# A change to a kernel

A Trainium2 kernel in Tile. Each change is traced through the code before it is run; then its result is given, and at the end why.

## The inputs

From the reference program:

~~~python
D_MODEL = 2048
BATCH = 1
SEQ = 512
DEPTH = 1
RMS_EPS = 1e-6
PLE_DIM = 256
SSD_HEAD_DIM = 64
SSD_INNER = D_MODEL
SSD_HEADS = SSD_INNER // SSD_HEAD_DIM
SSD_GROUPS = 4
SSD_STATE = 128
SSD_BC = SSD_GROUPS * SSD_STATE
SSD_CHUNK = 256
CONV_K = 4
CONV_CH = SSD_INNER + 2 * SSD_BC
POOL_WINDOWS = (2, 4, 8, 16)
POOL_WIDTH = D_MODEL
POOL_GROUPS = len(POOL_WINDOWS)
POOL_GROUP_W = POOL_WIDTH // POOL_GROUPS
ATTN_PATTERNS = ((128, 1), (512, 4), (2048, 16))
ATTN_HEAD_DIM = 128
ATTN_HEADS_PER_GROUP = 4
ATTN_HEADS = ATTN_HEADS_PER_GROUP * len(ATTN_PATTERNS)
ATTN_QKV_W = ATTN_HEADS * ATTN_HEAD_DIM
ATTN_OUT = ATTN_HEADS_PER_GROUP * ATTN_HEAD_DIM
ATTN_BLOCK = 128
N_BRANCHES = 3
IN_SIZES = (SSD_INNER, CONV_CH, SSD_HEADS,
            POOL_WIDTH, POOL_WIDTH,
            ATTN_QKV_W, ATTN_QKV_W, ATTN_QKV_W,
            ATTN_OUT,
            N_BRANCHES * D_MODEL)
N_IN = sum(IN_SIZES)
IN_SPLITS = tuple(int(s) for s in np.cumsum(IN_SIZES)[:-1])
~~~

The reference program's inputs, by name, type and shape:

~~~text
x: float32 [1, 512, 2048]
p: float32 [1, 1, 512, 256]
norm_g: float32 [1, 2048]
w_in: float32 [1, 2048, 20512]
conv_w: float32 [1, 4, 3072]
conv_b: float32 [1, 3072]
dt_bias: float32 [1, 32]
a_log: float32 [1, 32]
d_skip: float32 [1, 32]
ssd_norm_g: float32 [1, 2048]
w_br_ssd: float32 [1, 2048, 2048]
pool_w: float32 [1, 4, 512, 512]
pool_scale: float32 [1, 2048]
w_br_pool: float32 [1, 2048, 2048]
q_norm_g: float32 [1, 128]
k_norm_g: float32 [1, 128]
w_br_attn: float32 [1, 512, 2048]
w_out: float32 [1, 2048, 2048]
ple_norm_g: float32 [1, 2048]
w_ple_gate: float32 [1, 2048, 2048]
w_ple_proj: float32 [1, 256, 2048]
~~~

## The kernel

This version passes the check below. Parts that the changes do not touch are left out, as marked.

~~~python
from collections import deque
from contextlib import ExitStack
import concourse.bass as bass
import concourse.tile as tile
from concourse import mybir
from concourse.masks import make_identity
from concourse._compat import with_exitstack
F32 = mybir.dt.float32
F32R = mybir.dt.float32r
AF = mybir.ActivationFunctionType
ALU = mybir.AluOpType
AX = mybir.AxisListType
PSUM = bass.MemoryType.PSUM
DRAM = bass.MemoryType.DRAM
L = 512
D = 2048
NT = 52
EPS = 1e-6
NEG = -3e38
SCALE = 128.0 ** -0.5
Z_SSD, XBC, BM, CM, DT = 0, 2048, 4096, 4608, 5120
U_POOL, Z_POOL, QO, KO, VO, Z_ATT, GATES = 5152, 7200, 9248, 10784, 12320, 13856, 14368
# ... lines 23 to 25 left out
def hybrid_kernel(ctx: ExitStack, tc: tile.TileContext, x, p, norm_g, w_in, conv_w, conv_b, dt_bias, a_log,
# ... lines 27 to 29 left out
    V, A, G, PE = nc.vector, nc.scalar, nc.gpsimd, nc.tensor
    x, out = x[0], out[0]
    p, w_in, conv_w = p[0, 0], w_in[0], conv_w[0]
    w_br_ssd, pool_w, w_br_pool, w_br_attn = w_br_ssd[0], pool_w[0], w_br_pool[0], w_br_attn[0]
    w_out, w_ple_gate, w_ple_proj = w_out[0], w_ple_gate[0], w_ple_proj[0]
    const = ctx.enter_context(tc.tile_pool(name="const", bufs=1))
    big = ctx.enter_context(tc.tile_pool(name="big", bufs=2))
    wp = ctx.enter_context(tc.tile_pool(name="wp", bufs=3))
    psum = ctx.enter_context(tc.tile_pool(name="psum", bufs=3, space=PSUM))
    dram = ctx.enter_context(tc.tile_pool(name="dram", bufs=1, space=DRAM))
    held = {"stack": ctx.enter_context(ExitStack())}
    held["tp"] = held["stack"].enter_context(tc.tile_pool(name="tp", bufs=NT))
    def swap(name, as_=None):
        held["stack"].close()
        held["stack"] = ctx.enter_context(ExitStack())
        if name == "tp":
            held["tp"] = held["stack"].enter_context(tc.tile_pool(name="tq", bufs=NT))
        else:
            held["sp"] = held["stack"].enter_context(tc.tile_pool(name="sp", bufs=1))
    ctx.enter_context(tc.manual_schedule())
    def T(name="t", dtype=F32):
        return held["tp"].tile([128, L], dtype, name=name, tag="t")
    def PS():
        return psum.tile([128, L], F32, name="ps", tag="s", bufs=2)
    def PG():
# ... lines 55 to 61 stand in the diff
            try:
                next(q[0])
                return
            except StopIteration:
                q.popleft()
    def tick():
# ... lines 68 to 75 stand in the diff
            yield
    plan, raws, parts = [], {}, {}
    state = {"dma": 0, "split": 0}
    EARLY = 6
    def load(n):
        while state["dma"] <= n and state["dma"] < len(plan):
            if callable(plan[state["dma"]]):
                if "sp" not in held:
                    return
                plan[state["dma"]]("load")
            else:
                src, k, c = plan[state["dma"]]
                t = wp.tile([128, k, c], F32, name="raw", tag="raw", bufs=3)
                nc.sync.dma_start(out=t, in_=src.rearrange("(k p) c -> p k c", p=128))
                raws[state["dma"]] = t
            state["dma"] += 1
    def split(n):
        while state["split"] <= n and state["split"] < len(plan):
            i = state["split"]
            if callable(plan[i]) and "sp" not in held:
# ... lines 96 to 101 stand in the diff
                _, k, c = plan[i]
            if c == 32:
                hl = wp.tile([128, k, 2 * c], F32R, name="hi", tag="hi")
                A.copy(hl[:, :, 0:c], r)
                V.tensor_sub(hl[:, :, c:], r, hl[:, :, 0:c].bitcast(F32))
                parts[i] = hl
            else:
# ... lines 109 to 114 stand in the diff
                plan[i]("done")
            state["split"] += 1
            load(i + 3)
    jobs = []
    def product(ps, lh, ll, rh, rl, first, last):
        PE.matmul(ps, lhsT=lh, rhs=rh, start=first, stop=False)
        PE.matmul(ps, lhsT=lh, rhs=rl, start=False, stop=False)
        PE.matmul(ps, lhsT=ll, rhs=rh, start=False, stop=last)
    def job_a(w, c0, kn, xk, evac, pre=None, post=None):
        es = []
        for e in range(kn // 2):
            plan.append((w[e * 256:(e + 1) * 256, c0:c0 + L], 2, L))
            es.append(len(plan) - 1)
        def run():
            ps = {}
            for e, idx in enumerate(es):
                split(idx + (1 if idx < 4 else 2))
                hi, lo = parts.pop(idx)
                for t in range(4):
                    if e == 0:
                        ps[t] = PG()
                    for k in range(2):
                        kt = 2 * e + k
                        xh, xl = xk(kt, t)
                        product(ps[t], xh, xl, hi[:, k], lo[:, k], kt == 0, kt == kn - 1)
                if e == len(es) - 1:
                    for t in range(4):
                        evac(t, ps[t])
                    if post:
                        post()
                tick()
        jobs.append((pre, run))
    def job_b(w, c0, kn, xk, evac, pre=None, post=None, tiles=2):
        es = []
        for e in range(kn // 4):
            plan.append((w[e * 512:(e + 1) * 512, c0:c0 + tiles * 128], 4, tiles * 128))
            es.append(len(plan) - 1)
        def run():
            ps = {}
            for e, idx in enumerate(es):
                split(idx + 2)
                hi, lo = parts.pop(idx)
                for n in range(tiles):
                    if e == 0:
                        ps[n] = PG()
                    for k in range(4):
                        kt = 4 * e + k
                        xh, xl = xk(kt)
                        product(ps[n], hi[:, k, rows(n)], lo[:, k, rows(n)], xh, xl, kt == 0, kt == kn - 1)
                if e == len(es) - 1:
                    for n in range(tiles):
                        evac(n, ps[n])
                    if post:
                        post()
                tick()
        jobs.append((pre, run))
    def hook(f):
        jobs.append((f, lambda: None))
# ... lines 173 to 180 left out
    def make_left():
        sp = held["sp"]
        for n in ("S1", "S2", "S3", "S4"):
            SC[n] = tuple(sp.tile([128, 8, 256], F32R, name=n + "hl"[i], tag=n + "hl"[i]) for i in range(2))
        def part(i, name):
            return HT[i][:, 8 * (name[2] == "2") + q0:8 * (name[2] == "2") + q0 + 4,
                         256 * (name[1] == "2"):256 * (name[1] == "2") + 256].bitcast(F32)
        for q0 in (0, 4):
# ... lines 189 to 205 stand in the diff
            r = e * 256 + (1024 if n in "cd" else 0)
            c = c0 + (L if n in "bd" else 0)
            return w_in[r:r + 256, c:c + L].rearrange("(k p) c -> p k c", p=128)
        def fetch(n, e, small):
            if small:
                t = held["sp"].tile([128, 2, L], F32, name="rs", tag="rs", bufs=2)
            else:
                t = wp.tile([128, 2, L], F32, name="raw", tag="raw", bufs=3)
# ... lines 214 to 246 stand in the diff
        passes.append([(entry("a", e, (("a", False),)), entry("T2", e, (("b", True), ("d", False))),
                        entry("T3", e, ())) for e in range(4)])
# ... lines 249 to 277 stand in the diff
        def run():
            for es, names in zip(passes, lefts):
                for e in range(4):
                    for idx, name in zip(es[e], names):
                        split(idx + 2)
                        hi, lo = parts.pop(idx)
                        if e == 0:
                            ps[name] = ps.pop("L11") if name == "L12" else [PG(), PG()]
                        for t in range(2):
                            for k in range(2):
                                kt = 2 * e + k
                                xh, xl = left(name, kt, t)
                                first, last = e == 0 and k == 0 and name != "L12", e == 3 and k == 1
# ... lines 291 to 297 left out
    ident = const.tile([128, 128], F32, name="ident")
    make_identity(nc, ident)
    cols = const.tile([128, 188], F32, name="cols")
    SG, PSC, PLG, CB, QK, CW, DSK = 0, 16, 32, 48, 72, 76, 172
# ... lines 302 to 308 left out
    ss16, rt16 = sm(16), sm(16)
    ss16b, rt16b = sm(16), sm(16)
    scr16, scr16b = sm(16), sm(16)
    def rsqrt(dst, src, tmp, inv_n):
        V.tensor_scalar(src, src, inv_n, EPS, op0=ALU.mult, op1=ALU.add)
# ... lines 314 to 319 left out
    def split_to(hi, lo, src):
        A.copy(hi, src)
        V.tensor_sub(lo, src, hi.bitcast(F32))
    def split_scaled(hi, lo, ps, col):
        A.activation(hi, ps, AF.Identity, scale=col)
        V.scalar_tensor_tensor(lo, ps, col, hi.bitcast(F32), op0=ALU.mult, op1=ALU.subtract)
# ... lines 326 to 341 left out
    def load_columns():
        va, vb = T("va"), T("vb")
        V.memset(va[0:80, 0:128], 0.0)
        for o, ap, n in ((SG, ssd_norm_g, 16), (PSC, pool_scale, 16), (PLG, ple_norm_g, 16), (CB, conv_b, 24),
                         (QK, q_norm_g, 1), (QK + 1, k_norm_g, 1)):
            G.dma_start(out=va[o:o + n, 0:128], in_=ap[0].rearrange("(r c) -> r c", c=128))
        G.dma_start(out=vb[0:96, 0:128], in_=conv_w.rearrange("k (r c) -> (k r) c", c=128))
# ... lines 349 to 356 stand in the diff
        V.tensor_copy(cols[:, 0:76], ps[:, 0:76])
        V.tensor_copy(cols[:, CW:CW + 96], ps[:, 128:224])
        V.tensor_mul(cols[:, QK + 2:QK + 3], cols[:, QK:QK + 1], cols[:, QK + 1:QK + 2])
    def col(o):
        return cols[:, o:o + 1]
# ... lines 362 to 368 stand in the diff
            PE.matmul(ps[:, 0:128], lhsT=ident, rhs=ident, start=True, stop=True)
    def start():
        grow = T("grow")
        nc.sync.dma_start(out=grow[0:4], in_=norm_g.rearrange("o (r c) -> (o r) c", c=L))
        pt = load_p()
        load(0)
# ... lines 375 to 385 left out
        for kt in range(2):
            ps = PS()
            for t in range(4):
                c = (t % 2) * 256 + kt * 128
                PE.transpose(ps[:, rows(t)], pt[t // 2][:, c:c + 128], ident)
            pT[kt] = T("ph", F32R), T("pl", F32R)
            split_to(*pT[kt], ps)
        split(0)
        g_rows(0)
        g_rows(1)
        for j in range(2, 4):
# ... lines 397 to 402 stand in the diff
            A.activation(sq, xt[t][j], AF.Square, accum_out=ss16[:, 4 * t + j:4 * t + j + 1])
    def x_scale(t):
        V.tensor_reduce(rt16b[:, t:t + 1], ss16[:, 4 * t:4 * t + 4], axis=AX.X, op=ALU.add)
        rsqrt(rt16[:, t:t + 1], rt16b[:, t:t + 1], scr16[:, t:t + 1], 1.0 / D)
        for j in range(4):
            if j >= 2:
                G.tensor_scalar(xt[t][j], xt[t][j], rt16[:, t:t + 1], 1.0, op0=ALU.mult, op1=ALU.mult)
# ... lines 410 to 437 left out
    def hk(kt):
        return HT[0][:, kt], HT[1][:, kt]
    def hkt(kt, t):
        return HT[0][:, kt, rows(t)], HT[1][:, kt, rows(t)]
    def ple_evac(j):
        def f(t, ps):
            o = T("ple")
            if t % 4:
                V.tensor_copy(o, ps)
            else:
                A.copy(o, ps)
            nc.sync.dma_start(out=ple_d[rows(t), j * L:(j + 1) * L], in_=o)
        return f
    hook(start)
    hook(lambda: (x_sq(0), split(1), x_scale(0), x_sq(1)))
    hook(lambda: tasks.append(x_norm()))
# ... lines 454 to 478 stand in the diff
        m = T("mask")
        masks["t"] = m
        G.memset(m, 0.0)
        G.affine_select(out=m[:, 0:128], in_=m[:, 0:128], compare_op=ALU.is_ge, fill=NEG, base=0,
                        pattern=[[1, 128]], channel_multiplier=-1)
        G.affine_select(out=m[:, 128:256], in_=m[:, 128:256], compare_op=ALU.is_ge, fill=NEG, base=0,
                        pattern=[[-1, 128]], channel_multiplier=1)
        G.affine_select(out=m[:, 256:384], in_=m[:, 256:384], compare_op=ALU.is_ge, fill=NEG, base=0,
                        pattern=[[-1, 128]], channel_multiplier=1)
        v = m[:, 384:388]
        V.tensor_reduce(v, ident.rearrange("q (a c) -> q c a", c=4), axis=AX.X, op=ALU.max)
# ... lines 490 to 503 stand in the diff
            qv = raw[t].rearrange("q (h d) -> q h d", h=4)
            V.tensor_mul(qv, qv, rt[:, 4 * t:4 * t + 4][:, :, None].to_broadcast([128, 4, 128]))
        yield
        yield
        r = DIL[gi]
        for h in range(4):
            ps = PS()
# ... lines 511 to 517 left out
            if is_k:
                A.activation(ov, iv, AF.Identity, scale=col(QK + 2))
            else:
                A.copy(ov, iv)
# ... lines 522 to 529 stand in the diff
            oo[gi, h] = T("o")
        for b in range(4):
            wide = gi == 0 and b > 0
            kw = 256 if wide else 128
            nh = L // kw
            k0 = (b - 1) * 128 if wide else b * 128
# ... lines 536 to 543 left out
            for z in range(4 // nh):
# ... lines 545 to 550 left out
                ev = e.rearrange("q (h k) -> q h k", h=nh)
# ... lines 552 to 556 left out
            for z in range(4 // nh):
                for hh in range(nh):
                    c = 4 * b + z * nh + hh
                    ev = es[z][:, hh * kw:(hh + 1) * kw]
# ... lines 561 to 581 left out
            for h in range(4):
                if gi == 0:
                    ov, iv = oo[gi, h][:, rows(b)], ps[:, rows(h)]
                else:
                    ov, iv = oo[gi, h].rearrange("q (i r) -> q r i", r=4)[:, b], ps[:, rows(h)]
                if h % 2:
                    V.tensor_copy(ov, iv)
# ... lines 589 to 596 stand in the diff
    st_more = const.tile([128, 64], F32, name="st_more")
# ... lines 598 to 635 stand in the diff
        for gi in range(3):
            r = DIL[gi]
            for s in range(2):
                ps = PS()
                for b in range(4):
                    PE.transpose(ps[0:4, rows(b)], stat[gi][s][:, 4 * b:4 * b + 4], ident)
                o = T("st")
# ... lines 643 to 652 left out
        for gi in range(3):
# ... lines 654 to 658 left out
        V.tensor_add(z[0:4], z[0:4], rw[1, 1][0:4])
        V.tensor_add(z[0:4], z[0:4], rw[2, 1][0:4])
        for i in range(4):
            V.reciprocal(z[0:4, rows(i)], z[0:4, rows(i)])
            yield
        for gi in range(3):
            V.tensor_mul(rw[gi, 0][0:4], rw[gi, 0][0:4], z[0:4])
# ... lines 666 to 696 stand in the diff
    def dt_prep():
        d0 = T("dt0")
        dts["bias"], dts["a"] = d0[:, 0:32], d0[:, 32:64]
        dts["d0"] = d0
        for o, ap in ((0, dt_bias), (32, a_log)):
            nc.sync.dma_start(out=d0[:, o:o + 32], in_=row_bcast(ap, 32))
        A.activation(dts["a"], dts["a"], AF.Exp)
        c = T("tri")
        dts["c"] = c
        G.memset(c, 1.0)
# ... lines 707 to 718 stand in the diff
        dec, etot, t1, t2 = (d2[:, rows(i)] for i in range(4))
        t3, t4 = d0[:, rows(1)], d0[:, rows(2)]
        dts.update(dt=dt, acum=acum, ea=ea, dec=dec, etot=etot)
        yield
        yield
        ps = PS()
        for c in range(4):
            PE.transpose(ps[:, c * 64:c * 64 + 64], o[0:64, rows(c)], ident[0:64, 0:64])
        cv = lambda a: a.rearrange("q (c h) -> q c h", c=4)
        bc = lambda a: a[:, None, :].to_broadcast([128, 4, 32])
        pv = ps[:, 0:256].rearrange("q (c s h) -> q c s h", c=4, s=2)
        V.tensor_tensor(cv(t1), pv[:, :, 0], bc(dts["bias"]), op=ALU.add)
        V.tensor_tensor(cv(t1), pv[:, :, 1], cv(t1), op=ALU.add)
        V.scalar_tensor_tensor(t2, t1, -1.0, t1, op0=ALU.mult, op1=ALU.max)
        A.activation(t2, t2, AF.Exp, scale=-1.0)
        yield
        V.tensor_scalar(t3, t2, 2.0, None, op0=ALU.add)
# ... lines 736 to 743 left out
        V.scalar_tensor_tensor(t4, t4, 1.0, t2, op0=ALU.add, op1=ALU.mult)
        V.tensor_scalar(t1, t1, 0.0, None, op0=ALU.max)
        V.scalar_tensor_tensor(dt, t4, 2.0, t1, op0=ALU.mult, op1=ALU.add)
# ... lines 747 to 749 left out
        ps = PS()
# ... lines 751 to 759 left out
        ps = PS()
        PE.transpose(ps[:, 0:128], acum, ident)
        PE.transpose(ps[:, 128:256], ea, ident)
        V.tensor_copy(t1, ps[:, 0:128])
        V.tensor_copy(t2, ps[:, 128:256])
# ... lines 765 to 772 stand in the diff
            for c in range(4):
                PE.transpose(ps[:, rows(c)], bt[:, rows(c)], ident)
            btok[j] = T("btok")
            A.copy(btok[j], ps)
            ps = PS()
            for c in range(4):
                PE.matmul(ps[:, rows(c)], lhsT=bt[:, rows(c)], rhs=ct[:, rows(c)], start=True, stop=True)
            cbm[j] = T("cbm")
            V.tensor_mul(cbm[j].rearrange("q (c l) -> q c l", c=4), ps.rearrange("q (c l) -> q c l", c=4),
                         dts["tri"][:, None, :].to_broadcast([128, 4, 128]))
            yield
# ... lines 784 to 800 left out
    def ssd_core(j, t0):
# ... lines 802 to 805 left out
        st = {}
# ... lines 807 to 829 left out
        for c in range(4):
# ... lines 831 to 863 left out
            for k in range(4):
                o = conv[4 * j + k][:, rows(c)]
                V.scalar_tensor_tensor(o, o, col(DSK + 4 * j + k), y[:, rows(k)], op0=ALU.mult, op1=ALU.add)
# ... lines 867 to 981 stand in the diff
        def u_evac(i):
            def f(n, ps):
                u[2 * i + n] = T("u")
                A.copy(u[2 * i + n], ps)
# ... lines 986 to 1004 left out
        def zp_evac(i):
            def f(n, ps):
                zp[2 * i + n] = T("zp")
                A.activation(zp[2 * i + n], ps, AF.Silu)
            return f
        def lin_evac(i):
            def f(n, ps):
# ... lines 1012 to 1038 stand in the diff
                MT[n] = big.tile([128, 16, L], F32R, name="m" + n, tag="H")
        yield
        for k in range(4):
            kt = 4 * j + k
            ps = PS()
            for t in range(4):
                PE.transpose(ps[:, rows(t)], m[t, j][:, rows(k)], ident)
            A.copy(MT["h"][:, kt], ps)
# ... lines 1047 to 1053 stand in the diff
        for t in range(4):
            xn[t, j] = T("xn")
            nc.sync.dma_start(out=xn[t, j], in_=x[rows(t), j * L:(j + 1) * L])
    def wo_evac(j):
        def f(t, ps):
            V.tensor_add(xn[t, j], xn[t, j], ps)
            sq = T("sq")
            A.activation(sq, xn[t, j], AF.Square, accum_out=ss16[:, 4 * t + j:4 * t + j + 1])
# ... lines 1062 to 1076 left out
    for j in range(4):
        job_a(w_out, j * L, 16, lambda kt, t: (MT["h"][:, kt, rows(t)], MT["l"][:, kt, rows(t)]), wo_evac(j),
              pre=lambda j=j: load_x(j), post=lambda j=j: tasks.append(xn_task(j)))
# ... lines 1080 to 1084 left out
    def gate_evac(j):
        def f(t, ps):
            last = j == 3 and t in (1, 3)
            n = 2 if j == 3 and t == 3 else 1
            w = L // n
            s = T("sg") if last else ps
            eng = G if j == 3 and t == 1 else V
            for i in range(n):
                c = slice(i * w, (i + 1) * w)
                A.activation(s[:, c], ps[:, c], AF.Sigmoid, scale=rt16[:, t:t + 1])
                eng.tensor_tensor(ple[t][:, c], s[:, c], ple[t][:, c], op=ALU.mult)
                eng.tensor_tensor(xn[t, j][:, c], xn[t, j][:, c], ple[t][:, c], op=ALU.add)
                (nc.sync if j == 3 else G).dma_start(out=out[rows(t), j * L + i * w:j * L + (i + 1) * w], in_=xn[t, j][:, c])
        return f
    for j in range(4):
        job_a(w_ple_gate, j * L, 16, lambda kt, t: (Xh[kt][:, rows(t)], Xl[kt][:, rows(t)]), gate_evac(j),
              pre=(lambda j=j: load_ple(j)))
    for pre, run in jobs:
# ... lines 1103 to 1109 stand in the diff
_OUTS = [((1, 512, 2048), 'float32')]
def kernel(**inputs):
    import numpy as _np
    import concourse.bacc as _bacc
    import concourse.tile as _tile
    from concourse import mybir as _mybir
    from concourse.bass_utils import run_bass_kernel_spmd as _run
    nc = _bacc.Bacc("TRN2", target_bir_lowering=False, num_devices=1)
    arrays, args = {}, []
    for name in _INS:
        a = _np.ascontiguousarray(inputs[name])
        arrays[f"in_{name}_dram"] = a
        args.append(nc.dram_tensor(f"in_{name}_dram", a.shape, _mybir.dt.from_np(a.dtype), kind="ExternalInput").ap())
    for i, (shape, dtype) in enumerate(_OUTS):
        dt = _mybir.dt.from_np(_np.dtype(dtype))
        args.append(nc.dram_tensor(f"out_{i}_dram", shape, dt, kind="ExternalOutput").ap())
# ... lines 1126 to 1130 left out
~~~

## The check

Each version is built for the chip and then run in the instruction-level simulator with its race detector on. The run must end, and the outputs must be finite and agree with the reference within bounds. A version can fail by a data race, a semaphore race, a deadlock, NaN or inf, wrong values, a read of memory that it has not written, or a refusal by the build. The simulator fills memory that was never written with NaN and refuses most reads of bytes that still belong to an earlier tile. Tile gives a tile its slot at its first write; tiles of one tag take their slots in the order in which the code first writes them, while other ready work may be reordered; a deadlock over slots is found when the kernel is built. The race detector takes semaphore waits and drains, with what follows from them, as order. Queue order serves between TensorE's matmuls and transposes, except in the row-tile case below; on another engine it does not order a compute instruction's write after an earlier compute instruction's read, whatever the distance. It also counts as data races, when nothing orders them, two engines on one PSUM bank and 32-partition quadrant, reads included; two matmuls from different row tiles of one tiling mode into one bank and quadrant; and two Pool instructions in which different Q7 cores both read or both write the same 16 partitions, the cores being counted from each operand's start partition. A wait on an engine's compute instruction covers its earlier compute instructions. Most reads of SBUF or PSUM bytes last written under another tensor's name are refused, padding included.

## Change 1, to the kernel above

~~~diff
--- before.py
+++ after.py
@@ -55,7 +55,7 @@
         return psum.tile([128, L], F32, name="pg", tag="g", bufs=6)
     def rows(t):
         return slice(t * 128, (t + 1) * 128)
-    tasks, other = deque(), deque()
+    tasks, other, third = deque(), deque(), deque()
     now = {"t": 0}
     def step(q):
         while q:
@@ -68,8 +68,12 @@
         now["t"] += 1
         step(tasks)
         step(other)
+        step(third)
     def flush():
-        while tasks or other:
+        while tasks:
+            tick()
+    def flush_all():
+        while tasks or other or third:
             tick()
     def fresh(t0, n):
         while now["t"] < t0 + n:
@@ -96,6 +100,7 @@
                 return
             load(i)
             if callable(plan[i]):
+                plan[i]("mix")
                 r, k, c = plan[i]("raw"), 2, L
             else:
                 r = raws.pop(i)
@@ -109,6 +114,8 @@
                 hi = wp.tile([128, k, c], F32R, name="hi", tag="hi")
                 lo = wp.tile([128, k, c], F32R, name="lo", tag="lo")
                 A.copy(hi, r)
+                if state["dma"] > i + 1 and callable(plan[i + 1]):
+                    plan[i + 1]("mix")
                 (G if 1 < i < EARLY else V).tensor_tensor(lo, r, hi.bitcast(F32), op=ALU.subtract)
                 parts[i] = (hi, lo)
             if callable(plan[i]):
@@ -189,17 +196,22 @@
             x = {}
             for n in ("L11", "L21", "L22", "L12"):
                 x[n] = sp.tile([128, 4, 256], F32, name="x4", tag="t2", bufs=4)
-                (G if n == "L12" else V).tensor_tensor(x[n], part(0, n), part(1, n), op=ALU.add)
+                V.tensor_tensor(x[n], part(0, n), part(1, n), op=ALU.add)
+                if n in ("L21", "L12"):
+                    yield
             x["S3"] = sp.tile([128, 4, 256], F32, name="x4", tag="rs", bufs=2)
             V.tensor_sub(x["S3"], x["L11"], x["L21"])
             V.tensor_add(x["L22"], x["L21"], x["L22"])
+            yield
             V.tensor_sub(x["L11"], x["L22"], x["L11"])
             V.tensor_sub(x["L12"], x["L12"], x["L11"])
+            yield
             for n, o in (("S2", "L11"), ("S3", "S3"), ("S4", "L12"), ("S1", "L22")):
                 h, l = (SC[n][i][:, q0:q0 + 4] for i in range(2))
                 A.copy(h, x[o])
                 V.tensor_sub(l, x[o], h.bitcast(F32))
-            yield
+                if n in ("S3", "S1"):
+                    yield
     def s_block(c0, evac):
         raw, ps, st = {}, {}, {}
         def src(n, e):
@@ -214,33 +226,26 @@
             nc.sync.dma_start(out=t, in_=src(n, e))
             raw[n, e] = t
         def entry(name, e, loads):
+            mixed = []
             def f(what):
                 if what == "load":
                     for n, small in loads:
                         fetch(n, e, small)
-                elif what == "raw":
+                elif what == "mix":
+                    if mixed:
+                        return
+                    mixed.append(1)
                     if name == "T2":
                         V.tensor_sub(raw["b", e], raw["d", e], raw["b", e])
                         t = held["sp"].tile([128, 2, L], F32, name="t2", tag="t2", bufs=4)
                         V.tensor_add(t, raw["b", e], raw["a", e])
-                        raw["T2", e], raw["T3", e] = t, raw.pop(("b", e))
-                        raw.pop(("a", e)), raw.pop(("d", e))
+                        raw["T2", e] = t
                     elif name == "T1":
                         V.tensor_sub(raw["d", e], raw["d", e], raw["T2", e])
-                        return raw["d", e]
                     elif name == "T4":
                         V.tensor_sub(raw["T2", e], raw["T2", e], raw["c", e])
-                        return raw["T2", e]
-                    return raw[name, e]
-                elif name in ("T3", "T1", "T4", "c"):
-                    raw.pop(({"T1": "d", "T4": "T2"}.get(name, name), e))
-                    if name == "T4":
-                        raw.pop(("c", e), None)
-            if name == "c":
-                keep = f
-                def f(what):
-                    if what != "done":
-                        return keep(what)
+                elif what == "raw":
+                    return raw[{"T3": "b", "T1": "d", "T4": "T2"}.get(name, name), e]
             plan.append(f)
             return len(plan) - 1
         passes = []
@@ -249,29 +254,27 @@
         passes.append([(entry("d", e, (("d", False),)), entry("T1", e, ())) for e in range(4)])
         passes.append([(entry("c", e, (("c", False),)), entry("T4", e, ())) for e in range(4)])
         lefts = (("L11", "S2", "S3"), ("S4", "S1"), ("L12", "L22"))
-        def tile_():
-            return held["sp"].tile([128, L], F32, name="st", tag="st", bufs=8)
         def after(name):
             for t in range(2):
                 p = ps[name][t]
                 if name == "L11":
-                    st["u2", t] = tile_()
+                    st["u2", t] = st_tile()
                     A.copy(st["u2", t], p)
                 elif name == "S2":
                     V.tensor_add(st["u2", t], st["u2", t], p)
                 elif name == "S3":
-                    st["u3", t] = tile_()
+                    st["u3", t] = st_tile()
                     V.tensor_add(st["u3", t], st["u2", t], p)
                 elif name == "S4":
                     V.tensor_add(st["u2", t], st["u2", t], p)
                 elif name == "S1":
-                    o = tile_()
+                    o = st_tile()
                     V.tensor_add(st["u2", t], st["u2", t], p)
                     V.tensor_add(o, st["u3", t], p)
                     evac(t, 1, st["u2", t], st["u2", t])
                     evac(2 + t, 1, o, o)
                 elif name == "L12":
-                    evac(t, 0, p, tile_())
+                    evac(t, 0, p, st_tile())
                 elif name == "L22":
                     V.tensor_sub(st["u3", t], st["u3", t], p)
                     evac(2 + t, 0, st["u3", t], st["u3", t])
@@ -349,8 +352,8 @@
         for i in range(2):
             G.dma_start(out=cols[64 * i:64 * i + 64, DSK:DSK + 16],
                         in_=bass.AP(tensor=d_skip.tensor, offset=d_skip.offset + i, ap=[[0, 64], [2, 16]]))
-        yield
-        yield
+        return va, vb
+    def turn_columns(va, vb):
         ps = PS()
         PE.transpose(ps[:, 0:76], va[0:76, 0:128], ident[0:76, 0:76])
         PE.transpose(ps[:, 128:224], vb[0:96, 0:128], ident[0:96, 0:96])
@@ -362,7 +365,7 @@
     Hh = big.tile([128, 16, L], F32R, name="hh", tag="H")
     Hl = big.tile([128, 16, L], F32R, name="hl", tag="H")
     HT = [Hh, Hl]
-    gb = []
+    gb, vab = [], []
     def warm(n):
         ps = PG()
         for _ in range(n):
@@ -397,6 +400,7 @@
             gb.append(T("gb"))
             G.dma_start(out=gb[j], in_=row_bcast(norm_g, L, j * L))
         load_xt(3)
+        vab.append(load_columns())
     def x_sq(t):
         for j in range(4):
             sq = T("sq")
@@ -454,25 +458,69 @@
     for j in range(4):
         job_a(w_ple_proj, j * L, 2, lambda kt, t: (pT[kt][0][:, rows(t)], pT[kt][1][:, rows(t)]), ple_evac(j))
     hook(flush)
+    hook(lambda: turn_columns(*vab.pop()))
     gate_d = dram.tile([3, L, D], F32, name="gate_d")
+    qkv_d = dram.tile([L, GATES - QO], F32, name="qkv_d")
+    bc_d = dram.tile([8, 128, L], F32, name="bc_d")
+    dt_d = dram.tile([64, L], F32, name="dt_d")
+    def st_tile():
+        return held["sp"].tile([128, L], F32, name="st", tag="st", bufs=8)
     def gate_evac(br, j):
         def f(t, half, src, o):
             A.activation(o, src, AF.Sigmoid)
             c = (j + half) * L
             nc.scalar.dma_start(out=gate_d[br, rows(t), c:c + L], in_=o)
         return f
+    def qkv_evac(c0):
+        def f(t, half, src, o):
+            if src is not o:
+                A.copy(o, src)
+            c = c0 - QO + half * L
+            nc.scalar.dma_start(out=qkv_d[rows(t), c:c + L], in_=o)
+        return f
     def enter():
         swap("sp")
-        load(state["split"])
-        split(state["split"])
         tasks.append(make_left())
-        step(tasks)
     hook(enter)
-    for br in (0, 2, 1):
+    dt_job_entry = len(plan)
+    plan.append((w_in[:, DT:DT + 32], 16, 32))
+    def dt_run():
+        split(dt_job_entry + 2)
+        hl = parts.pop(dt_job_entry)
+        ps = PG()
+        for kt in range(16):
+            xh, xl = hk(kt)
+            PE.matmul(ps[0:64], lhsT=hl[:, kt], rhs=xh, start=kt == 0, stop=False)
+            PE.matmul(ps[0:64], lhsT=hl[:, kt], rhs=xl, start=False, stop=kt == 15)
+        o = st_tile()
+        A.copy(o[0:64], ps[0:64])
+        nc.scalar.dma_start(out=dt_d[:, :], in_=o[0:64])
+        tick()
+    jobs.append((None, dt_run))
+    conv = {}
+    def conv_evac(ct0, get):
+        def f(n, ps):
+            ct = ct0 + n
+            a = get()
+            A.activation(a, ps, AF.Identity, bias=col(CB + ct), scale=col(CW + 72 + ct))
+            for s in range(1, 4):
+                V.scalar_tensor_tensor(a[:, s:], ps[:, :L - s], col(CW + (3 - s) * 24 + ct), a[:, s:],
+                                       op0=ALU.mult, op1=ALU.add)
+            A.activation(a, a, AF.Silu)
+            if ct >= 16:
+                nc.scalar.dma_start(out=bc_d[ct - 16], in_=a)
+            else:
+                conv[ct] = a
+        return f
+    for ct in range(16, 24, 2):
+        job_b(w_in, XBC + ct * 128, 16, hk, conv_evac(ct, st_tile))
+    hook(flush)
+    for b in range(5):
+        s_block(QO + 1024 * b, qkv_evac(QO + 1024 * b))
+    for br in (2, 0, 1):
         for j in (0, 2):
             s_block(GATES + br * D + j * L, gate_evac(br, j))
     hook(lambda: swap("tp"))
-    hook(lambda: tasks.append(load_columns()))
     qT, kT, vv, oo, stat = {}, {}, {}, {}, {}
     masks = {}
     def make_masks():
@@ -490,14 +538,48 @@
         V.tensor_scalar(v, v, -NEG, NEG, op0=ALU.mult, op1=ALU.add)
         mv = m[:, 256:384].rearrange("q (a c) -> q a c", c=4)
         V.tensor_tensor(mv, mv, v[:, None, :].to_broadcast([128, 32, 4]), op=ALU.min)
-    def qk_evac(raw, ss):
-        def f(t, ps):
-            q, sq = T("q"), T("sq")
-            A.copy(q, ps)
-            G.tensor_tensor(sq, q, q, op=ALU.mult)
+    def qkv_src(name, gi, t):
+        c = {"q": QO, "k": KO, "v": VO, "z": Z_ATT}[name] - QO + gi * L
+        if name == "v" and gi > 0:
+            return qkv_d.rearrange("(i r) c -> r i c", r=4)[t, :, c:c + L]
+        return qkv_d[rows(t), c:c + L]
+    def fetch_qkv(name, gi):
+        r = {}
+        for t in range(4):
+            r[t] = T(name)
+            nc.sync.dma_start(out=r[t], in_=qkv_src(name, gi, t))
+        return r
+    def qk_prep(name, gi, dst):
+        ss, rt, tmp = (ss16, rt16, scr16) if name == "q" else (ss16b, rt16b, scr16b)
+        raw = fetch_qkv(name, gi)
+        yield
+        yield
+        for t in range(4):
+            sq = T("sq")
+            G.tensor_tensor(sq, raw[t], raw[t], op=ALU.mult)
             V.tensor_reduce(ss[:, 4 * t:4 * t + 4], sq.rearrange("q (h d) -> q h d", h=4), axis=AX.X, op=ALU.add)
-            raw[t] = q
-        return f
+            if t % 2:
+                yield
+        yield from qk_norm(gi, raw, ss, rt, tmp, dst, name == "k")
+    at = {"begun": -1, "done": -1}
+    def prep_all():
+        for gi in range(3):
+            while at["begun"] < gi - 1:
+                yield
+            yield from qk_prep("q", gi, qT)
+            while at["done"] < gi - 1:
+                yield
+            yield from qk_prep("k", gi, kT)
+            at[gi] = True
+        yield from dt_task()
+        yield from ssd_prep()
+    def attn_all():
+        for gi in range(3):
+            while gi not in at:
+                yield
+            at["begun"] = gi
+            yield from attn_core(gi)
+            at["done"] = gi
     def qk_norm(gi, raw, ss, rt, tmp, dst, is_k):
         rsqrt(rt, ss, tmp, 1.0 / 128)
         for t in range(4):
@@ -522,8 +604,11 @@
             dst[gi, h] = o
             if h % 2 == 1:
                 yield
-    def attn_core(gi, t0):
-        yield from fresh(t0, 2)
+    def attn_core(gi):
+        for t, v in fetch_qkv("v", gi).items():
+            vv[gi, t] = v
+        yield
+        yield
         nm, den = stat[gi]
         r = DIL[gi]
         for h in range(4):
@@ -589,8 +674,9 @@
                 else:
                     A.copy(ov, iv)
             yield
-        if gi == 2:
-            other.append(combine())
+        for h in range(4):
+            G.dma_start(out=oo_d[gi, h], in_=oo[gi, h])
+    oo_d = dram.tile([3, 4, 128, L], F32, name="oo_d")
     sm_mx = sm(4)
     for gi in range(3):
         stat[gi] = (sm(16), sm(16)) if gi == 0 else None
@@ -598,38 +684,6 @@
     stat[1] = (st_more[:, 0:16], st_more[:, 16:32])
     stat[2] = (st_more[:, 32:48], st_more[:, 48:64])
     hook(make_masks)
-    def v_perm(gi):
-        def f(kt, t):
-            if gi == 0:
-                return hkt(kt, t)
-            return tuple(HT[i][:, kt].rearrange("q (i r) -> q r i", r=4)[:, t] for i in range(2))
-        return f
-    def v_evac(gi):
-        def f(t, ps):
-            v = T("v")
-            if t % 2:
-                V.tensor_copy(v, ps)
-            else:
-                A.copy(v, ps)
-            vv[gi, t] = v
-        return f
-    def attention(gi):
-        rq, rk = {}, {}
-        job_a(w_in, QO + gi * L, 16, hkt, qk_evac(rq, ss16),
-              post=lambda: tasks.append(qk_norm(gi, rq, ss16, rt16, scr16, qT, False)))
-        job_a(w_in, KO + gi * L, 16, hkt, qk_evac(rk, ss16b),
-              post=lambda: tasks.append(qk_norm(gi, rk, ss16b, rt16b, scr16b, kT, True)))
-        job_a(w_in, VO + gi * L, 16, v_perm(gi), v_evac(gi), post=lambda: tasks.append(attn_core(gi, now["t"])))
-    for gi in range(3):
-        attention(gi)
-    za_d = dram.tile([4, 128, L], F32, name="za_d")
-    ya_d = dram.tile([4, 128, L], F32, name="ya_d")
-    def za_evac(j):
-        def f(n, ps):
-            z = T("za")
-            A.activation(z, ps, AF.Silu)
-            nc.scalar.dma_start(out=za_d[2 * j + n], in_=z)
-        return f
     w_d = dram.tile([12, L], F32, name="w_d")
     def combine():
         rw = {}
@@ -666,31 +720,29 @@
             G.dma_start(out=w_d[4 * gi:4 * gi + 4, :], in_=rw[gi, 0][0:4])
         yield
         yield
+        za = fetch_qkv("z", 0)
         for h in range(4):
             for gi in range(3):
-                wb = T("wb")
+                wb, o = T("wb"), T("o")
                 nc.sync.dma_start(out=wb, in_=row_bcast(w_d, L, (4 * gi + h) * L))
-                rw[gi, h, "b"] = wb
+                nc.sync.dma_start(out=o, in_=oo_d[gi, h])
+                rw[gi, h, "b"], oo[gi, h] = wb, o
             yield
             for gi in range(3):
                 (V if gi == 0 else G).tensor_tensor(oo[gi, h], oo[gi, h], rw[gi, h, "b"], op=ALU.mult)
+            ps, z = PS(), T("za")
+            for t in range(4):
+                PE.transpose(ps[:, rows(t)], za[t][:, rows(h)], ident)
+            A.activation(z, ps, AF.Silu)
             yield
             o = oo[0, h]
             V.tensor_add(o, o, oo[1, h])
             V.tensor_add(o, o, oo[2, h])
-            G.dma_start(out=ya_d[h], in_=o)
-    conv = {}
-    def conv_evac(ct0):
-        def f(n, ps):
-            ct = ct0 + n
-            a = T("cv")
-            A.activation(a, ps, AF.Identity, bias=col(CB + ct), scale=col(CW + 72 + ct))
-            for s in range(1, 4):
-                V.scalar_tensor_tensor(a[:, s:], ps[:, :L - s], col(CW + (3 - s) * 24 + ct), a[:, s:],
-                                       op0=ALU.mult, op1=ALU.add)
-            A.activation(a, a, AF.Silu)
-            conv[ct] = a
-        return f
+            V.tensor_mul(o, o, z)
+            a, b = T("yah", F32R), T("yal", F32R)
+            split_to(a, b, o)
+            Yah[h] = (a, b)
+    Yah = {}
     dts = {}
     acT_d = dram.tile([128, 128], F32, name="acT_d")
     eaT_d = dram.tile([128, 128], F32, name="eaT_d")
@@ -707,12 +759,10 @@
         G.affine_select(out=c[:, 0:128], in_=c[:, 0:128], compare_op=ALU.is_ge, fill=0.0, base=0,
                         pattern=[[1, 128]], channel_multiplier=-1)
         dts["tri"], dts["one"] = c[:, 0:128], c[:, 128:256]
-    hook(dt_prep)
-    def dt_evac(ps):
+    def dt_task():
+        dt_prep()
         o = T("dtf")
-        A.copy(o[0:64], ps[0:64])
-        other.append(dt_task(o))
-    def dt_task(o):
+        nc.sync.dma_start(out=o[0:64], in_=dt_d[:, :])
         d1, d2 = T("dt1"), T("dt2")
         d0 = dts["d0"]
         dt, da, acum, ea = (d1[:, rows(i)] for i in range(4))
@@ -765,8 +815,13 @@
         G.dma_start(out=acT_d[:, :], in_=t1)
         G.dma_start(out=eaT_d[:, :], in_=t2)
     btok, cbm = {}, {}
-    def ssd_prep(t0):
-        yield from fresh(t0, 2)
+    def ssd_prep():
+        for j in range(4):
+            for i in (16 + j, 20 + j):
+                conv[i] = T("cv")
+                nc.sync.dma_start(out=conv[i], in_=bc_d[i - 16])
+        yield
+        yield
         for j in range(4):
             bt, ct = conv[16 + j], conv[20 + j]
             ps = PS()
@@ -867,115 +922,13 @@
             ssd_done[j] = c
             yield
     ssd_done = {}
-    dt_job_entry = len(plan)
-    plan.append((w_in[:, DT:DT + 32], 16, 32))
-    def dt_run():
-        split(dt_job_entry + 2)
-        hl = parts.pop(dt_job_entry)
-        ps = PG()
-        for kt in range(16):
-            xh, xl = hk(kt)
-            PE.matmul(ps[0:64], lhsT=hl[:, kt], rhs=xh, start=kt == 0, stop=False)
-            PE.matmul(ps[0:64], lhsT=hl[:, kt], rhs=xl, start=False, stop=kt == 15)
-        dt_evac(ps)
-        tick()
-    jobs.append((None, dt_run))
-    for ct in range(16, 24, 2):
-        job_b(w_in, XBC + ct * 128, 16, hk, conv_evac(ct),
-              post=(lambda: tasks.append(ssd_prep(now["t"]))) if ct == 22 else None)
-    for j in range(4):
-        for i in range(2):
-            ct = 4 * j + 2 * i
-            job_b(w_in, XBC + ct * 128, 16, hk, conv_evac(ct),
-                  post=(lambda j=j: tasks.append(ssd_core(j, now["t"]))) if i else None)
-    Y, Yh, Yl, sq_sum = conv, {}, {}, {}
-    def z_evac(kt0):
-        def f(n, ps):
-            kt = kt0 + n
-            assert ssd_done[kt // 4] == 3
-            z = T("zs")
-            A.activation(z, ps, AF.Silu)
-            y = Y[kt]
-            V.tensor_mul(y, y, z)
-            A.activation(z, y, AF.Square)
-            if kt == 0:
-                sq_sum["t"] = z
-            else:
-                G.tensor_tensor(sq_sum["t"], sq_sum["t"], z, op=ALU.add)
-        return f
-    for kt in range(0, 16, 2):
-        job_b(w_in, Z_SSD + kt * 128, 16, hk, z_evac(kt))
-    def y_norm():
-        yield
-        s, r, v = sq_sum["t"], T("r"), T("v")
-        ps = PS()
-        PE.matmul(ps, lhsT=dts["one"], rhs=s, start=True, stop=True)
-        V.tensor_scalar(v, ps, 1.0 / D, EPS, op0=ALU.mult, op1=ALU.add)
-        A.activation(s, v, AF.Sqrt)
-        for i in range(4):
-            V.reciprocal(r[:, rows(i)], s[:, rows(i)])
-        V.tensor_mul(s, r, r)
-        V.tensor_mul(s, s, v)
-        V.tensor_scalar(s, s, -0.5, 1.5, op0=ALU.mult, op1=ALU.add)
-        V.tensor_mul(r, r, s)
-        yield
-        for k0 in range(0, 16, 3):
-            ks = range(k0, min(k0 + 3, 16))
-            for kt in ks:
-                V.scalar_tensor_tensor(Y[kt], Y[kt], col(SG + kt), r, op0=ALU.mult, op1=ALU.mult)
-            for kt in ks:
-                Yh[kt], Yl[kt] = T("yh", F32R), T("yl", F32R)
-                A.copy(Yh[kt], Y[kt])
-                (V if kt % 3 == 0 else G).tensor_tensor(Yl[kt], Y[kt], Yh[kt].bitcast(F32), op=ALU.subtract)
-            yield
-    hook(lambda: tasks.append(y_norm()))
-    for j in range(2):
-        job_b(w_in, Z_ATT + j * 256, 16, hk, za_evac(j))
-    m, gs, MT = {}, {}, {}
-    def load_gates(br, j):
-        for t in range(4):
-            gs[t, j] = T("g")
-            nc.sync.dma_start(out=gs[t, j], in_=gate_d[br, rows(t), j * L:(j + 1) * L])
-    def merge(br, w, kn, xk, first, pre=None, after=None):
-        def ev(j):
-            def f(t, ps):
-                g = gs.pop((t, j))
-                V.tensor_mul(g, g, ps)
-                if first:
-                    m[t, j] = g
-                else:
-                    G.tensor_tensor(m[t, j], m[t, j], g, op=ALU.add)
-            return f
-        for j in range(4):
-            job_a(w, j * L, kn, lambda kt, t: tuple(a[:, rows(t)] for a in xk(kt)), ev(j),
-                  pre=lambda j=j: (pre() if pre and j == 0 else None, load_gates(br, j)),
-                  post=(lambda j=j: after(j)) if after else None)
-    merge(0, w_br_ssd, 16, lambda kt: (Yh[kt], Yl[kt]), True, pre=flush)
-    Yah = {}
-    def ya_split():
-        for h in range(4):
-            y, z = T("ya"), T("za")
-            nc.sync.dma_start(out=y, in_=ya_d[h])
-            nc.sync.dma_start(out=z, in_=za_d[h])
-            Yah[h] = (y, z)
-        yield
-        yield
-        for h in range(4):
-            y, z = Yah[h]
-            V.tensor_mul(y, y, z)
-            a, b = T("yah", F32R), T("yal", F32R)
-            split_to(a, b, y)
-            Yah[h] = (a, b)
-            yield
-    def merge_att():
-        merge(2, w_br_attn, 4, lambda kt: Yah[kt], False, pre=flush)
-    hook(lambda: tasks.append(ya_split()))
     inv = const.tile([128, 16], F32, name="inv")
     def make_inv():
         for t in range(16):
             G.memset(inv[:, t:t + 1], 1.0 / (t + 1))
     hook(make_inv)
-    Yp, Yph = {}, {}
+    Yph = {}
+    yp_d = dram.tile([16, 128, L], F32, name="yp_d")
     def pool_group(g):
         w = WINDOWS[g]
         u, zp, pl = {}, {}, {}
@@ -1012,27 +965,109 @@
                 k = 2 * i + n
                 kt = 4 * g + k
                 V.scalar_tensor_tensor(zp[k], ps, col(PSC + kt), zp[k], op0=ALU.mult, op1=ALU.mult)
-                Yp[kt] = zp[k]
+                G.dma_start(out=yp_d[kt], in_=zp[k])
             return f
         for i in range(2):
             job_b(w_in, U_POOL + g * L + i * 256, 16, hk, u_evac(i),
                   post=(lambda: tasks.append(pooled())) if i else None)
-        if g == 0:
-            merge_att()
         for i in range(2):
             job_b(w_in, Z_POOL + g * L + i * 256, 16, hk, zp_evac(i))
         for i in range(2):
             job_b(pool_w[g], i * 256, 4, lambda kt: pl[kt], lin_evac(i), pre=flush)
+    hook(lambda: (third.append(prep_all()), other.append(attn_all())))
     for g in range(4):
         pool_group(g)
-    def yp_split():
+    hook(flush_all)
+    for j in range(4):
+        for i in range(2):
+            ct = 4 * j + 2 * i
+            job_b(w_in, XBC + ct * 128, 16, hk, conv_evac(ct, lambda: T("cv")),
+                  post=(lambda j=j: tasks.append(ssd_core(j, now["t"]))) if i else None)
+    Y, Yh, Yl, sq_sum = conv, {}, {}, {}
+    def z_evac(kt0):
+        def f(n, ps):
+            kt = kt0 + n
+            assert ssd_done[kt // 4] == 3
+            z = T("zs")
+            A.activation(z, ps, AF.Silu)
+            y = Y[kt]
+            V.tensor_mul(y, y, z)
+            A.activation(z, y, AF.Square)
+            if kt == 0:
+                sq_sum["t"] = z
+            else:
+                G.tensor_tensor(sq_sum["t"], sq_sum["t"], z, op=ALU.add)
+        return f
+    hook(lambda: other.append(combine()))
+    for kt in range(0, 16, 2):
+        job_b(w_in, Z_SSD + kt * 128, 16, hk, z_evac(kt))
+    def y_norm():
+        yield
+        s, r, v = sq_sum["t"], T("r"), T("v")
+        ps = PS()
+        PE.matmul(ps, lhsT=dts["one"], rhs=s, start=True, stop=True)
+        V.tensor_scalar(v, ps, 1.0 / D, EPS, op0=ALU.mult, op1=ALU.add)
+        A.activation(s, v, AF.Sqrt)
+        for i in range(4):
+            V.reciprocal(r[:, rows(i)], s[:, rows(i)])
+        V.tensor_mul(s, r, r)
+        V.tensor_mul(s, s, v)
+        V.tensor_scalar(s, s, -0.5, 1.5, op0=ALU.mult, op1=ALU.add)
+        V.tensor_mul(r, r, s)
+        yield
         for kt in range(16):
-            a, b = T("yph", F32R), T("ypl", F32R)
-            split_to(a, b, Yp[kt])
-            Yph[kt] = (a, b)
-            if kt % 3 == 2:
+            V.scalar_tensor_tensor(Y[kt], Y[kt], col(SG + kt), r, op0=ALU.mult, op1=ALU.mult)
+            if kt % 4 == 3:
                 yield
-    hook(lambda: tasks.append(yp_split()))
+        for k0 in range(0, 16, 2):
+            while k0 >= 8 and not at.get("merge0"):
+                yield
+            for kt in (k0, k0 + 1):
+                Yh[kt], Yl[kt] = T("yh", F32R), T("yl", F32R)
+                A.copy(Yh[kt], Y[kt])
+                V.tensor_tensor(Yl[kt], Y[kt], Yh[kt].bitcast(F32), op=ALU.subtract)
+            yield
+    m, gs, MT = {}, {}, {}
+    m_d = dram.tile([L, L], F32, name="m_d")
+    def load_gates(br, j):
+        for t in range(4):
+            if j == 3 and (t, 3) not in m and br != 2:
+                m[t, 3] = T("m")
+                nc.sync.dma_start(out=m[t, 3], in_=m_d[rows(t), :])
+            gs[t, j] = T("g")
+            nc.sync.dma_start(out=gs[t, j], in_=gate_d[br, rows(t), j * L:(j + 1) * L])
+    def merge(br, w, kn, xk, first, last=None, after=None):
+        def ev(j):
+            def f(t, ps):
+                g = gs.pop((t, j))
+                V.tensor_mul(g, g, ps)
+                if first and j == 3:
+                    G.dma_start(out=m_d[rows(t), :], in_=g)
+                elif first:
+                    m[t, j] = g
+                else:
+                    G.tensor_tensor(m[t, j], m[t, j], g, op=ALU.add)
+            return f
+        for j in range(4):
+            job_a(w, j * L, kn, lambda kt, t: tuple(a[:, rows(t)] for a in xk(kt)), ev(j),
+                  pre=lambda j=j: (last() if last and j == 3 else None, load_gates(br, j)),
+                  post=(lambda j=j: after(j)) if after else None)
+    def yp_stream():
+        yp = {}
+        for kt in range(0, 18, 2):
+            yield
+            for k in (kt - 2, kt - 1):
+                if k >= 0:
+                    Yph[k] = T("yph", F32R), T("ypl", F32R)
+                    split_to(*Yph[k], yp[k])
+            for k in (kt, kt + 1):
+                if k < 16:
+                    yp[k] = T("yp")
+                    nc.sync.dma_start(out=yp[k], in_=yp_d[k])
+    hook(lambda: other.append(y_norm()))
+    merge(2, w_br_attn, 4, lambda kt: Yah[kt], True)
+    hook(lambda: (at.update(merge0=True), step(other)))
+    merge(0, w_br_ssd, 16, lambda kt: (Yh[kt], Yl[kt]), False, last=lambda: other.append(yp_stream()))
     def m_turn(j):
         if j == 0:
             for i, n in enumerate("hl"):
@@ -1047,7 +1082,7 @@
             V.tensor_sub(MT["l"][:, kt], ps, MT["h"][:, kt].bitcast(F32))
             if k % 2:
                 yield
-    merge(1, w_br_pool, 16, lambda kt: Yph[kt], False, pre=flush, after=lambda j: tasks.append(m_turn(j)))
+    merge(1, w_br_pool, 16, lambda kt: Yph[kt], False, after=lambda j: tasks.append(m_turn(j)))
     hook(lambda: [step(tasks) for _ in range(2)])
     xn, Xh, Xl = {}, {}, {}
     def load_x(j):
@@ -1103,7 +1138,7 @@
         if pre:
             pre()
         run()
-    flush()
+    flush_all()
 _INS = ['x', 'p', 'norm_g', 'w_in', 'conv_w', 'conv_b', 'dt_bias', 'a_log', 'd_skip', 'ssd_norm_g', 'w_br_ssd',
         'pool_w', 'pool_scale', 'w_br_pool', 'q_norm_g', 'k_norm_g', 'w_br_attn', 'w_out', 'ple_norm_g',
         'w_ple_gate', 'w_ple_proj']
~~~

### Trace

1. Diff, in order.
 - Queues: `third` is added; `flush` drains `tasks` only, `flush_all` drains all three.
 - `split`: a "mix" call on entry i before its raw read, and another on entry i+1 between `A.copy(hi, r)` and the subtraction into `lo` (tags raw, hi, lo).
 - `make_left`: all sums on Vector, more yields (tags t2, rs).
 - `s_block`: Vector work moves from "raw" to "mix"; the pops go; `tile_` becomes `st_tile`.
 - `load_columns`/`turn_columns` split, run before the swap.
 - New DRAM tiles `qkv_d`, `bc_d`, `dt_d`, `oo_d`, `yp_d`, `m_d`.
 - The dt job, the B/C conv jobs and 5 new s_blocks run in the sp phase; gate order becomes 2, 0, 1.
 - Attention reads q, k, v, z from DRAM in generators; pool groups move ahead of the XBC jobs; merges are reordered to 2, 0, 1.

2. Columns. `va` rows 0 to 79 are memset, then DMAs fill rows 0 to 73; the transpose reads 0:76. `vb[0:96]` is filled and read. The turn stands after `hook(flush)` and before the first `conv_evac`, which reads `col(CB + ct)`. `hook(enter)` swaps after it. Closed.

3. Plan indices at the start. The four `w_ple_proj` entries are 0..3, dt is 4, the B/C entries are 5..20, and the first s_block begins at 21. By idx=3, `split(4)` has run and `load(7)` has followed: raws 5, 6, 7 take three raw slots after 4 has been consumed. `dt_run` calls `split(6)`: hi tiles 4, 5, 6 fill three slots. Entry 5 goes to Pool since 1 < 5 < 6; its operands are all in SBUF. Legal.

4. `make_left` timing. Per `q0` there are yields after L21, after L12, two in the middle, and after S3 and S1: six, twelve in all. Ticks before the S tiles are needed: 1 (dt) + 16 (four job_b of four entries), then `hook(flush)`. t2 requests are eight x4 tiles over four slots. Split lookahead in the last B/C job (idx 19) reaches entry 21, whose split calls the "mix" of entry 22 for T2 with e=0; that is near tick 16, past twelve. No cycle over t2.

5. Now the "mix" move, first pass, e=0 (entries a=21, T2=22, T3=23). Splitting 21: `r` is `raw["a",0]`; `A.copy(hi, r)`; then `plan[22]("mix")` makes `b = d - b` and `t = b + a`. It writes b and the new tile, never a. The following `lo = r - hi` still sees a. Splitting 22 returns `raw["T2",0]`, and 23 returns `raw["b",0]`, which is T3. Are b and d loaded? `load(i + 3)` after entry i-1 gives `state["dma"]` = i+3, so yes. Correct here.

6. Raw slots in that pass: at a_e the live raws are a_e, d_e and, after `load(i+3)`, a_{e+1}. d_{e+1} is requested only after T2_e's split, when a_e has had its last read. rs holds b_e and b_{e+1}. The slots suffice.

7. Second pass, entries `("d", e)` then `("T1", e)`. Within the block d_0 is offset 12, T1_0 offset 13, so plan 33 and 34. Split of 33: `plan[33]("mix")` has name "d" and does nothing. `r = plan[33]("raw")` is `raw["d",0]`. `A.copy(hi, r)` gives hi = round(d). Is the i+1 call taken? `state["dma"]` is 36 after entry 32's `load(35)`, above 34, and plan[34] is callable, so it is. Its `mixed` list is empty, so it runs `V.tensor_sub(raw["d", e], raw["d", e], raw["T2", e])`.

8. Does that overwrite the tile that `r` names? `raw["d", e]` is the same tile object as `r`; no copy lies between. Next in program order comes `tensor_tensor(lo, r, hi.bitcast(F32), op=ALU.subtract)`, with `r` now d − T2. Hence lo = d − T2 − hi, and hi + lo = d − T2 rather than d. Tile orders the write after the scalar copy's read and the subtraction after the write, so the result is deterministic, with no race.

9. Was it right before? Formerly the T1 subtraction sat under "raw", called when entry 34 was split, after entry 33's `lo` was written. So the old timing kept d whole. The later split of 34 finds `mixed` set and returns d − T2, which is correct for T1; only the S4 operand is harmed.

10. Reach. `lefts[1]` is `("S4", "S1")`, so S4's right operand is the corrupted d. S4's product is added by `V.tensor_add(st["u2", t], st["u2", t], p)`, and `evac(t, 1, st["u2", t], ...)` sends that out. T2 is a sum of weight blocks, so the error has the size of the weights themselves. It recurs for e = 1, 2, 3 (offsets 14, 16, 18) and for every block: q, k, v, the attention gate and all branch gates, for the upper-right quarter of each block. Each quantity stays finite: sigmoid is bounded and q/k are normalised.

11. Third pass: c then T4. The early mix is `T2 = T2 - c`, writing T2, while `r` is c. `lo` is right. T2's slot of e=0 is reused only by the next block's first mix, after T4_3 has been split. Closed.

12. `flush` draining only `tasks`: attention sits in `third` and `other`; `hook(flush_all)` precedes the XBC jobs, whose `ssd_core` needs `btok` and `cbm`. The handshakes `at["begun"]`, `at["done"]` and `at[gi]` wait only on earlier stages: q of gi waits on begun gi−1, and attention of gi waits on k of gi. No circle.

13. Merge timing. `y_norm` takes six steps before its first pair; merge(2) offers 8 ticks and the hook one more, giving kt 0..5 before merge(0) reads kt 0, 1, if combine has already ended. Several of combine's lines are left out; 32 Z ticks stand between its hook and that of `y_norm`. For merge(1), Yph 0, 1 are split on the third step of `yp_stream`, and eight ticks are available.

14. Slots of tag "t" (52): the peak with pool groups beside attention cannot be added up, since many allocating lines are left out. A build deadlock there remains possible but nothing printed shows one.

15. Weighing. The certain fault is the overwritten d in step 8: on every schedule, finite and of full size. A slot deadlock would be met earlier, but it is only a possibility. The forecast is wrong values in the output.

Verdict before the run: it gives wrong values (chance of passing: 3 in 100).

### Result

The version deadlocked.

~~~text
DeadlockException: Deadlock detected!
Tile raw_15580 (needed by I-15581, InstDMACopy from kernel.py::93) is waiting for a slot of tag 'raw' (without tag= or offset=, a tile's tag is its name) of pool 'wp' (bufs=3); all of that tag's slots are held by raw_15438, raw_15496, raw_15542.
Tile ypl_15573 (needed by I-15575, InstTensorTensor from kernel.py::325) is waiting for a slot of tag 't' of pool 'tq' (bufs=52); all of that tag's slots are held by g_13958, g_13960, g_13962, g_13964, g_14048, g_14050, g_14052, g_14054, g_14132, g_14134, g_14136, g_14138, g_15484, g_15486, g_15488, g_15490, m_15140, m_15144, m_15148, m_15152, yp_15536, yph_15254, yph_15258, yph_15296, yph_15300, yph_15338, yph_15342, yph_15380, yph_15384, yph_15422, yph_15426, yph_15472, yph_15476, yph_15526, yph_15530, yph_15568, yph_15572, ypl_15255, ypl_15259, ypl_15297, ypl_15301, ypl_15339, ypl_15343, yp [cut]
If the tiles on a line above must be live at the same time, raise bufs= for their tag or give some of them another tag.
  line 1161, in kernel: with _tile.TileContext(nc) as tc:
~~~

## Trying a fix

The message, cut after `ypl`, names a 53rd tile of tag 't', `ypl_15573`, for 52 slots. In `merge(1)` live tiles are 16 of `m` (twelve named `g`, four `m_15140` to `m_15152`), four gates from `g_15484`, 16 `yph`, 15 `ypl` and `yp_15536`: 52. The gates wait for products needing that last `ypl`; `raw_15580` is likely held up behind it. `yp_stream` needs ten steps; `last=lambda: other.append(yp_stream())` leaves it the eight ticks of `merge(0)` with j=3, so `load_gates(1, 0)` precedes the last two pairs. A repair can finish the stream after that job's evacuations free their gates and before the next gates: a hook between the merges. Separately, step 8's overwritten `d` is mended by subtracting before "mix".

~~~diff
--- before.py
+++ after.py
@@ -115,7 +115,7 @@
                 lo = wp.tile([128, k, c], F32R, name="lo", tag="lo")
                 A.copy(hi, r)
+                (G if 1 < i < EARLY else V).tensor_tensor(lo, r, hi.bitcast(F32), op=ALU.subtract)
                 if state["dma"] > i + 1 and callable(plan[i + 1]):
                     plan[i + 1]("mix")
-                (G if 1 < i < EARLY else V).tensor_tensor(lo, r, hi.bitcast(F32), op=ALU.subtract)
                 parts[i] = (hi, lo)
             if callable(plan[i]):
@@ -1069,4 +1069,5 @@
     hook(lambda: (at.update(merge0=True), step(other)))
     merge(0, w_br_ssd, 16, lambda kt: (Yh[kt], Yl[kt]), False, last=lambda: other.append(yp_stream()))
+    hook(lambda: [step(other) for _ in range(2)])
     def m_turn(j):
         if j == 0:
~~~

Two steps complete the stream while no gates need to stay: 16 + 32 plus two `yp` is 50. The four new gates then wait only for earlier `yp` splits, and 16 + 32 + 4 fills exactly 52. With `lo` written before T1's subtraction, S4 receives d whole. Remaining risks are an allocation in a left-out line of the output phase, with no slot to spare, and value errors that the deadlock hid. Passing is likelier than not. Chance of passing: 76 in 100.

The patched version passed the check.

The run confirms that the two patched places together pass; the patched version was not run on a chip. The hook cures the deadlock: the stream ends before the gates take their slots. It moves the last two steps of `yp_stream` ahead of `merge(1, ...)` in program order. The `split` hunk gives up the early "mix" between copy and subtraction; it was not run alone, so its need rests on the code.

## Why change 1 failed

The rule is the build's: a tile that finds its tag's slots full can wait only for a holder that is freed without it. Here the gates are freed in `ev(j)`, after products that read the waiting tile. Before the change, `pre=flush` ran `yp_split` to its end before `load_gates`, so 32 + 16 + 4 filled the 52 slots with the sources already free.

On a chip. The build stops while the instructions are being ordered, so no program exists and nothing reaches a chip.

The trace in hindsight. Step 14 looked in the wrong place. It took the peak to be the one "with pool groups beside attention", whose lines are indeed partly left out, and left the peak in `merge(1, ...)` uncounted, although every holder there is printed: `m[t, j] = g`, `m[t, 3] = T("m")`, `gs[t, j] = T("g")`, `T("yph", F32R), T("ypl", F32R)` and `yp[k] = T("yp")`, against `NT = 52`.

Step 13 stopped at "eight ticks are available". That shows Yph 0 and 1 are in time, but not whether the stream ends before the next job's gates are loaded.

Step 15 then ranked the deadlock below wrong values, although a build stop is met first. The overwritten `raw["d", e]` of steps 7 to 10 follows from the printed code, but its effect was not run. The patched version lacks it: `lo` is subtracted before the "mix" of the next entry.

To carry over. When a change replaces a flush before a job by a generator that runs alongside it, list every live tile of the shared tag at each of the generator's steps, its source tile and the job's own prefetched tiles included, and compare with `bufs`. If no holder can be freed without work that needs the waiting tile, one slot too few is a deadlock.
